# A change to a kernel

A Trainium2 kernel in Tile for eight cores. Each change is traced through the code before it is run; then its result is given, and at the end why.

## The inputs

From the reference program:

~~~python
D_MODEL = 2048
BATCH = 1
SEQ = 1024
DEPTH = 1
CTX_LEN = 256
GRID_W = 64
MIX_WIDTH = D_MODEL
POOL_WIDTH = MIX_WIDTH // 2
SSM_WIDTH = MIX_WIDTH - POOL_WIDTH
POOL_WINDOWS = (2, 4, 8, 16)
POOL_GROUPS = len(POOL_WINDOWS)
POOL_GROUP_W = POOL_WIDTH // POOL_GROUPS
SSM_GROUP_CH = 16
SSM_GROUPS = SSM_WIDTH // SSM_GROUP_CH
SSM_STATE = 64
DT_MIN = 1e-3
DT_MAX = 1e-1
EPS = 1e-6
kernel_name = "hybrid_pool_s5_prefix_dit_block"
_drawn_inputs = setup_float32
def setup_float32(seed: int = 0) -> dict:
    key = jax.random.key(0)
    k = jax.random.split(key, 24)
    nrm = jax.random.normal
    D, G, N, H = D_MODEL, SSM_GROUPS, SSM_STATE, SSM_GROUP_CH
    n_idx = jnp.arange(N, dtype=jnp.float32)
    return {
        "x": nrm(k[0], (BATCH, SEQ, D), jnp.float32),
        "c": nrm(k[1], (BATCH, D), jnp.float32),
        "ctx": nrm(k[2], (BATCH, CTX_LEN, D), jnp.float32),
        "c_ctx": nrm(k[3], (D,), jnp.float32),
        "ada_w": nrm(k[4], (DEPTH, D, 3 * D), jnp.float32) * (0.5 * D ** -0.5),
        "ada_b": 0.01 * nrm(k[5], (DEPTH, 3 * D), jnp.float32),
        "norm_g": 1.0 + 0.01 * nrm(k[6], (DEPTH, D), jnp.float32),
        "in_w": nrm(k[7], (DEPTH, D, 2 * MIX_WIDTH), jnp.float32) * D ** -0.5,
        "pool_w": nrm(k[8], (DEPTH, POOL_GROUPS, POOL_GROUP_W, POOL_GROUP_W), jnp.float32) * POOL_GROUP_W ** -0.5,
        "pool_scale": 1.0 + 0.1 * nrm(k[9], (DEPTH, POOL_WIDTH), jnp.float32),
        "s5_lam_re": -0.5 + 0.01 * nrm(k[10], (DEPTH, 2, G, N), jnp.float32),
        "s5_lam_im": jnp.pi * n_idx + 0.01 * nrm(k[11], (DEPTH, 2, G, N), jnp.float32),
        "s5_log_dt": jax.random.uniform(k[12], (DEPTH, 2, G), jnp.float32,
                                        minval=math.log(DT_MIN), maxval=math.log(DT_MAX)),
        "s5_b_re": nrm(k[13], (DEPTH, 2, G, N, H), jnp.float32) * (2 * H) ** -0.5,
        "s5_b_im": nrm(k[14], (DEPTH, 2, G, N, H), jnp.float32) * (2 * H) ** -0.5,
        "s5_c_re": nrm(k[15], (DEPTH, 2, G, H, N), jnp.float32) * N ** -0.5,
        "s5_c_im": nrm(k[16], (DEPTH, 2, G, H, N), jnp.float32) * N ** -0.5,
        "s5_d": nrm(k[17], (DEPTH, SSM_WIDTH), jnp.float32),
        "glu_w": nrm(k[18], (DEPTH, SSM_WIDTH, 2 * SSM_WIDTH), jnp.float32) * SSM_WIDTH ** -0.5,
        "glu_b": 0.01 * nrm(k[19], (DEPTH, 2 * SSM_WIDTH), jnp.float32),
        "out_w": nrm(k[20], (DEPTH, MIX_WIDTH, D), jnp.float32) * MIX_WIDTH ** -0.5,
        "final_g": 1.0 + 0.01 * nrm(k[21], (D,), jnp.float32),
    }
def setup_float32(seed=0):
    import zlib
    import numpy as np
    out = dict(_drawn_inputs(seed))
    spreads = {}
    factors = {'ctx': 64.0,
     'c_ctx': 64.0,
     'ada_b': 8.0,
     'norm_g': 31.402,
     'pool_scale': 4.068,
     's5_lam_re': 64.0,
     's5_lam_im': 54.392,
     's5_log_dt': 64.0,
     's5_b_re': 64.0,
     's5_b_im': 64.0,
     's5_c_re': 64.0,
     's5_c_im': 64.0,
     'glu_b': 64.0,
     'final_g': 29.898}
    for name, (base, spread) in spreads.items():
        noise = np.random.default_rng([zlib.crc32(name.encode()), seed]).standard_normal(out[name].shape)
        drawn = base * np.exp(spread * noise) if base else spread * noise
        out[name] = __import__('jax').numpy.asarray(drawn.astype(out[name].dtype))
    for name, factor in factors.items():
        out[name] = (out[name] * factor).astype(out[name].dtype)
    return out
def setup_inputs():
    return {k: jnp.asarray(v).astype(jnp.bfloat16) for k, v in setup_float32(0).items()}
~~~

## The kernel

This version passes the check below. Parts that the changes do not touch are left out, as marked.

~~~python
import math
import ml_dtypes
import numpy as np
import concourse.bass as bass
import concourse.tile as tile
from concourse import mybir
from concourse.replica_groups import get_dma_mask_from_physical, logical_to_physical_core_id, CoreAddress
BF = mybir.dt.bfloat16
F32 = mybir.dt.float32
ACT = mybir.ActivationFunctionType
OP = mybir.AluOpType
GROUPS = [list(range(8))]
EPS = 1e-6
MAGIC = 12582912.0
TWO_PI = 6.2831845
def input_shard_spec():
    A = ("core_a", "core_b", "hbm")
    return {
        "x": (None, A, None),
        "ctx": (None, A, None),
        "c": (None, A),
        "c_ctx": (A,),
        "ada_w": (None, A, None),
        "s5_lam_re": (None, None, A, None),
        "s5_lam_im": (None, None, A, None),
        "s5_log_dt": (None, None, A),
        "s5_b_re": (None, None, A, None, None),
        "s5_b_im": (None, None, A, None, None),
        "s5_c_re": (None, None, A, None, None),
        "s5_c_im": (None, None, A, None, None),
        "s5_d": (None, A),
        "out_w": (None, None, A),
    }
def _route(arm, r):
    peer = logical_to_physical_core_id(arm.logical - arm.logical % 8 + r, 0)
    a = CoreAddress.from_physical(peer)
    return a.pnc, a.rid, get_dma_mask_from_physical(arm.pa.phys, peer)
def _engines(arm, r):
    src = logical_to_physical_core_id(arm.logical - arm.logical % 8 + r, 0)
    return bin(get_dma_mask_from_physical(src, arm.pa.phys)).count("1")
def _per_core():
    band = np.zeros((8, 128, 3, 128), np.float32)
# ... lines 43 to 45 left out
        def near(a):
            return (a[None, :] - h <= a[:, None]) & (a[:, None] < a[None, :] + h)
        def cnt(a, n):
            return (np.clip(a + h, 0, n) - np.clip(a - h, 0, n))[None, :]
# ... lines 50 to 53 left out
SHARE = {
    "adaS": "A0", "adaG": "A0", "bpa0": "A0", "adaH": "A1", "bpa1": "A1",
    "w_ps": "W0", "bsaP0": "W0", "w_zz": "W1", "bsaP1": "W1",
    "xa0": "X0", "xa1": "X1", "xa2": "X2", "xa3": "X3",
    "ca": "CA", "ow": "CA", "cn": "CN", "gw": "CN",
    "rt": "R0", "w1": "R0", "v": "R0", "rtu": "R1", "w2": "R1", "m0": "M0", "Vt": "M0", "m1": "M1", "hs": "M1",
    "Qx": "QX", "Qcr": "QC0", "y_sb": "YS", "zt0": "XN", "zt1": "XN", "mA": "QC0", "Qci": "QC1", "zA": "QC1", "DD": "DD", "bp": "DD", "hct": "QT",
    "u_sb": "US", "zs0": "US", "ucT": "UC", "zs1": "UC", "QT": "QT", "xres": "QT", "xr": "XR", "fin": "XR",
    "yT0": "xt0", "yT1": "xt1", "sgm": "xt2", "yg": "xt3", "junk": "J", "m0p": "J", "cr": "CR", "m1p": "XN", "pw": "CR", "xn": "XN", "upc": "A1",
}
ENG = mybir.EngineType
def kernel(tc, ins, outs):
    with tc.manual_schedule(engines={ENG.PE, ENG.Pool, ENG.SP, ENG.DVE, ENG.Activation}):
        _body(tc, ins, outs)
def _body(tc, ins, outs):
    nc = tc.nc
    V, S, G, PE, SY = nc.vector, nc.scalar, nc.gpsimd, nc.tensor, nc.sync
# ... lines 71 to 74 left out
    table = np.concatenate([eq, ep, np.ones((128, 1)), np.full((128, 1), 8.0)], 1).astype(np.float32)
    table_d = nc.inline_tensor(table, "table_c")
    iota_d = nc.inline_tensor(np.tile(np.arange(160), (128, 1)).astype(np.float32), "iota_c")
    ident_d = nc.inline_tensor(np.eye(128).astype(ml_dtypes.bfloat16), "ident_c")
    band_d = nc.inline_tensor(_per_core().astype(ml_dtypes.bfloat16), "band_c")
    with tc.sbuf_pool(name="sb", bufs=1) as sb, tc.psum_pool(name="ps", bufs=8) as pp:
        def T(shape, dt, name, tag=None):
            return sb.tile(shape, dt, name=name, tag=tag or SHARE.get(name, name))
        def edge(inst, dep, kind):
            tc.add_manual_dep(inst.ins, dep.ins.name, mybir.DependencyInfo(kind, mybir.DependencyReason.DATA), reason="issue order")
            return inst
        def after(inst, dep):
            return edge(inst, dep, mybir.DependencyClass.Sync)
        def bank(name, dt=F32):
            return pp.tile([128, 512 if dt == F32 else 1024], dt, name=name, tag="bank")
        xr = T([128, 2048], BF, "xr")
        cr = T([32, 2048], BF, "cr")
        cv = T([128, 2, 2], BF, "cv")
        etab = T([128, 18], F32, "etab")
        iota = T([128, 160], F32, "iota")
        shifts = T([128, 384], BF, "shifts")
        ident = shifts[:, 128:256]
        rowsA = T([40, 128], BF, "rowsA")
        rowsB = T([48, 128], BF, "rowsB")
        ldt = T([8, 2], BF, "ldt")
        adaS = T([128, 2, 2048], BF, "adaS")
        adaH = T([128, 2, 2048], BF, "adaH")
        w_ps = T([128, 16, 2, 128], BF, "w_ps")
        w_zz = T([128, 2, 16, 128], BF, "w_zz")
        w_z = [w_zz[:, z] for z in range(2)]
        Br = T([128, 8, 16], BF, "Br")
        Bi = T([128, 8, 16], BF, "Bi")
        crow = T([128, 2, 128], BF, "crow")
        drow = T([128, 128], BF, "drow")
        ones = T([128, 128], BF, "ones")
        one = T([128, 1], F32, "one")
        hpi = T([128, 1], F32, "hpi")
        warm = T([128, 1], F32, "warm")
        Qxt = T([128, 2, 8, 15, 16], BF, "Qx")
        Qx = [Qxt[:, 0], Qxt[:, 1]]
        xaf = [T([128, 4128], BF, f"xa{j}") for j in range(4)]
        xa = [t[:, 0:4096].rearrange("p (r f) -> p r f", r=8) for t in xaf]
        aw = ins["ada_w"][0].rearrange("(k p) c -> p k c", p=128)
        iw = ins["in_w"][0].rearrange("(k p) c -> p k c", p=128)
        S.dma_start(out=cv[:, :, 0], in_=ins["c"][0].rearrange("(k p) -> p k", p=128))
        S.dma_start(out=cv[:, :, 1], in_=ins["c_ctx"][:].rearrange("(k p) -> p k", p=128))
        SY.dma_start(out=xr[:], in_=ins["x"][0])
        G.memset(one[:], 1.0)
        G.memset(rowsA[:], 0.0)
        G.memset(shifts[:, 0:128], 0.0)
        G.memset(shifts[:, 256:384], 0.0)
        SY.dma_start(out=ident, in_=ident_d[:])
        SY.dma_start(out=rowsA[0:8, :].rearrange("g (d n) -> g d n", d=2), in_=ins["s5_lam_re"][0].rearrange("d g n -> g d n"))
        SY.dma_start(out=rowsA[8:16, :].rearrange("g (d n) -> g d n", d=2), in_=ins["s5_lam_im"][0].rearrange("d g n -> g d n"))
        SY.dma_start(out=ldt[:], in_=ins["s5_log_dt"][0].rearrange("d g -> g d"))
        SY.dma_start(out=adaS[:], in_=aw[:, :, 2048:4096])
        SY.dma_start(out=etab[:], in_=table_d[:])
        SY.dma_start(out=adaH[:], in_=aw[:, :, 0:2048])
        SY.dma_start(out=rowsB[0:16, :], in_=ins["norm_g"][0].rearrange("(j p) -> j p", p=128))
        SY.dma_start(out=rowsB[16:48, :], in_=ins["ada_b"][0, 0:4096].rearrange("(j p) -> j p", p=128))
        pid = SY.partition_id()
        G.memset(ones[:], 1.0)
        for t in xaf:
            G.memset(t[:, 4096:4128], 0.0)
        S.activation(out=warm[:], in_=one[:], func=ACT.Sqrt)
        V.memset(hpi[:], math.pi / 2)
        def square_sum(src, n, name):
            junk = T([128, 2048], BF, "junk")
            ss = T([128, 1], F32, name + "_ss")
            S.activation(out=junk[0:n, :], in_=src, func=ACT.Square, accum_out=ss[0:n, :])
            return ss
        def inv_rms(ss, n, name):
            rin = T([128, 1], F32, name + "_rin")
            V.tensor_scalar(out=rin[0:n, :], in0=ss[0:n, :], scalar1=1.0 / 2048, scalar2=EPS, op0=OP.mult, op1=OP.add)
            S.sqrt(out=rin[0:n, :], in_=rin[0:n, :])
            V.reciprocal(out=rin[0:n, :], in_=rin[0:n, :])
            return rin
        V.tensor_copy(out=rowsA[32:40, :].rearrange("g (d n) -> g d n", d=2), in_=ldt[:].unsqueeze(2).broadcast_to([8, 2, 64]))
        b = bank("colp", BF)
        PE.transpose(b[:, 0:40], rowsA[:], ident[0:40, 0:40])
        cols = T([128, 40], F32, "cols")
        V.tensor_copy(out=cols[:], in_=b[:, 0:40])
        xn = T([128, 2048], BF, "xn")
        cn = T([32, 2048], BF, "cn")
        rin = inv_rms(square_sum(xr[:], 128, "rx"), 128, "rx")
        th = T([128, 4], F32, "th")
        cvf = cv[:].rearrange("p a b -> p (a b)")
        S.activation(out=th[:], in_=cvf, func=ACT.Tanh, scale=0.5)
        lre, lim, ldc = cols[:, 0:8], cols[:, 8:16], cols[:, 32:40]
        dt = T([128, 8], F32, "dt")
        S.activation(out=dt[:], in_=ldc, func=ACT.Exp)
        for h in range(4):
            V.tensor_scalar(out=xn[:, 512 * h:512 * h + 512], in0=xr[:, 512 * h:512 * h + 512], scalar1=rin[:], scalar2=None, op0=OP.mult)
        xt = [T([128, 16, 4, 8], BF, f"xt{j}") for j in range(4)]
        ct = T([128, 16, 32], BF, "ct")
        ca = T([128, 8, 16, 32], BF, "ca")
        xtp = []
        for j in range(4):
            b = bank(f"xtp{j}", BF)
            for q in range(4):
                PE.transpose(b[:, 128 * q:128 * q + 128], xn[:, 128 * (4 * j + q):128 * (4 * j + q) + 128], ident)
            xtp.append(b)
        def xt_copy(e, j):
            return e(out=xt[j][:].rearrange("p c k e -> p k c e"), in_=xtp[j][:, 0:512].rearrange("p (k c e) -> p k c e", k=4, c=16))
        xt_copy(S.copy, 0)
        V.tensor_scalar(out=th[:], in0=th[:], scalar1=1.0, scalar2=0.5, op0=OP.add, op1=OP.mult)
        sc = T([128, 2, 2], BF, "sc")
        V.tensor_tensor(out=sc[:].rearrange("p a b -> p (a b)"), in0=th[:], in1=cvf, op=OP.mult)
        ar = T([128, 8], F32, "ar")
        rho = T([128, 8], F32, "rho")
        V.tensor_tensor(out=ar[:], in0=lre, in1=dt[:], op=OP.mult)
        V.tensor_tensor(out=rho[:], in0=lim, in1=dt[:], op=OP.mult)
# ... lines 187 to 189 left out
        tmp8 = T([128, 8], F32, "tmp8")
        eb = etab[:].unsqueeze(1).broadcast_to([128, 8, 18])
        V.tensor_tensor(out=mag[:], in0=ar[:].unsqueeze(2).broadcast_to([128, 8, 18]), in1=eb, op=OP.mult)
        V.tensor_scalar(out=rho[:], in0=rho[:], scalar1=1.0 / (2.0 * math.pi), scalar2=None, op0=OP.mult)
        def frac(eng, out, in_, tmp):
            eng.tensor_scalar(out=tmp, in0=in_, scalar1=MAGIC, scalar2=MAGIC, op0=OP.add, op1=OP.subtract)
            eng.tensor_tensor(out=out, in0=in_, in1=tmp, op=OP.subtract)
        S.activation(out=mag[:], in_=mag[:], func=ACT.Exp)
        frac(V, rho[:], rho[:], tmp8[:])
        V.tensor_tensor(out=ang[:], in0=rho[:].unsqueeze(2).broadcast_to([128, 8, 18]), in1=eb, op=OP.mult)
        frac(V, ang[:], ang[:], tmpa[:])
        absa = T([128, 8, 18], F32, "absa")
        V.scalar_tensor_tensor(out=absa[:], in0=ang[:], scalar=0.25, in1=ang[:], op0=OP.is_gt, op1=OP.subtract)
        shp = T([128, 64], F32, "shp")
        def ada(src, i):
            b = bank(f"ada{i}")
            first = None
            for j in range(16):
                for k in range(2):
                    m = PE.matmul(b[:, 2 * j:2 * j + 2], src[:, k, 128 * j:128 * j + 128], sc[:, k], start=k == 0, stop=k == 1)
                    first = first or m
            return b, first
        def load_ps(j, dep):
            ks = slice(4 * j, 4 * j + 4)
            for w in range(2):
                d = SY.dma_start(out=w_ps[:, ks, w], in_=iw[:, ks, bass.ds(pid * 128 + 1024 * w, 128)])
                if w == 0 and dep is not None:
                    after(d, dep)
        bS, _ = ada(adaS, 0)
        bH, mH = ada(adaH, 1)
        load_ps(0, mH)
        load_ps(1, None)
        SY.dma_start(out=cr[:], in_=ins["ctx"][0])
        V.tensor_copy(out=shp[:, 0:32], in_=bS[:, 0:32])
        sg = T([128, 8, 64], F32, "sg")
        Are = T([128, 8, 18], F32, "Are")
        Aim = T([128, 8, 18], F32, "Aim")
        S.activation(out=Aim[:], in_=ang[:], func=ACT.Sin, scale=TWO_PI)
        S.activation(out=Are[:], in_=absa[:], func=ACT.Sin, scale=-TWO_PI, bias=hpi[:])
        S.copy(out=shp[:, 32:64], in_=bH[:, 0:32])
        S.activation(out=warm[:], in_=one[:], func=ACT.Sqrt)
        V.tensor_tensor(out=Are[:], in0=Are[:], in1=mag[:], op=OP.mult)
        V.tensor_tensor(out=Aim[:], in0=Aim[:], in1=mag[:], op=OP.mult)
        den = T([128, 8], F32, "den")
        t0 = T([128, 8], F32, "t0")
        t1 = T([128, 8], F32, "t1")
        t2 = T([128, 8], F32, "t2")
        fr = T([128, 8], F32, "fr")
        fi = T([128, 8], F32, "fi")
        V.tensor_tensor(out=den[:], in0=lre, in1=lre, op=OP.mult)
        V.tensor_tensor(out=t0[:], in0=lim, in1=lim, op=OP.mult)
        V.tensor_tensor(out=den[:], in0=den[:], in1=t0[:], op=OP.add)
        V.reciprocal(out=den[:], in_=den[:])
        V.tensor_scalar(out=t0[:], in0=Are[:, :, 16], scalar1=-1.0, scalar2=None, op0=OP.add)
        V.tensor_tensor(out=t1[:], in0=t0[:], in1=lre, op=OP.mult)
        V.tensor_tensor(out=t2[:], in0=Aim[:, :, 16], in1=lim, op=OP.mult)
        V.tensor_tensor(out=t1[:], in0=t1[:], in1=t2[:], op=OP.add)
        V.tensor_tensor(out=fr[:], in0=t1[:], in1=den[:], op=OP.mult)
        V.tensor_tensor(out=t1[:], in0=Aim[:, :, 16], in1=lre, op=OP.mult)
        V.tensor_tensor(out=t2[:], in0=t0[:], in1=lim, op=OP.mult)
        V.tensor_tensor(out=t1[:], in0=t1[:], in1=t2[:], op=OP.subtract)
        V.tensor_tensor(out=fi[:], in0=t1[:], in1=den[:], op=OP.mult)
# ... lines 252 to 255 left out
        b = bank("colb", BF)
        PE.transpose(b[:, 0:48], rowsB[:], ident[0:48, 0:48])
        colb = T([128, 48], F32, "colb")
        V.tensor_copy(out=colb[:], in_=b[:, 0:48])
        b = bank("spin")
        for _ in range(9):
            PE.matmul(b[:], ident, xn[:, 0:512], start=True, stop=True)
        Cr = T([128, 8, 16], BF, "Cr")
        Ci = T([128, 8, 16], BF, "Ci")
        nCi = T([128, 8, 16], BF, "nCi")
        mod = T([128, 2, 16, 2], F32, "mod")
        rt = T([128, 8, 160], F32, "rt")
        rtu = T([128, 8, 160], F32, "rtu")
        CT = T([128, 8, 160], BF, "CT")
        ST = T([128, 8, 160], BF, "ST")
        DD = T([128, 8, 16], BF, "DD")
# ... lines 272 to 280 left out
        def outer(e, ta, tb, out, A0, B0, A1, B1, op):
            def ex(a):
                return a.unsqueeze(3).broadcast_to(s4)
            def bx(x):
                return x.unsqueeze(2).broadcast_to(s4)
            e.tensor_tensor(out=ta, in0=ex(A0), in1=bx(B0), op=OP.mult)
            e.tensor_tensor(out=tb, in0=ex(A1), in1=bx(B1), op=OP.mult)
            yield None
            yield e.tensor_tensor(out=out, in0=ta, in1=tb, op=op)
        def xchg(outs_, ins_, sem, pattern, gather):
            cc_.remote_dma_broadcast_einops(outs_, ins_, remote_sem=sem, **{"repeat" if gather else "rearrange": pattern})
            cc_.wait_inc(sem, 16, acquire=[outs_])
        def xkv(k):
            return xa[k // 4].rearrange("p r (c k e) -> p k (r c) e", k=4, e=8)[:, k % 4]
        def modulate(j, n=4, s=0):
            for k in range(4 * j + s, 4 * j + n):
                V.tensor_scalar(out=xkv(k), in0=xkv(k), scalar1=mod[:, 0, k, 0:1], scalar2=mod[:, 1, k, 0:1], op0=OP.mult, op1=OP.add)
        ups = [bank(f"ups{h}") for h in range(4)]
        def proj(j, n=4, s=0):
            for k in range(4 * j + s, 4 * j + n):
                xv = xkv(k)
                for e in range(8):
                    PE.matmul(ups[e // 2][:, 256 * (e % 2):256 * (e % 2) + 256], xv[:, :, e], w_ps[:, k].rearrange("p a b -> p (a b)"), start=k == 0 and e % 2 == 0, stop=k == 15 and e % 2 == 1)
        def spread(i):
            S.copy(out=Qx[i][0:64, :, 0:8], in_=Qc[i][0:64])
            S.copy(out=Qx[i][64:128, :, 7:15], in_=Qc[i][64:128])
        with tc.collective(replica_groups=GROUPS, shared_outs=[sg[:], ca[:]] + xa, sems=6) as cc_:
            def xgather(j):
                xchg(xa[j], xt[j][:].rearrange("p c k e -> p (c k e)"), cc_.sems[2 + j], "R p f -> S p R f", True)
            xgather(0)
            xchg(sg[:], shp[:], cc_.sems[0], "R p f -> S p R f", True)
            G.memset(Qxt[:].rearrange("p a b c d -> p (a b c d)").bitcast(F32), 0.0)
            for d in range(2):
                G.dma_start(out=Br[64 * d:64 * d + 64], in_=ins["s5_b_re"][0, d].rearrange("g n c -> n g c"))
                G.dma_start(out=Bi[64 * d:64 * d + 64], in_=ins["s5_b_im"][0, d].rearrange("g n c -> n g c"))
            gcol, adab = colb[:, 0:16], colb[:, 16:48]
            V.tensor_reduce(out=mod[:].rearrange("p i a b -> p (i a b)"), in_=sg[:].rearrange("p r f -> p f r"), axis=mybir.AxisListType.X, op=OP.add)
            V.tensor_tensor(out=mod[:, 0], in0=mod[:, 0], in1=adab[:, 16:32].unsqueeze(2).broadcast_to([128, 16, 2]), op=OP.add)
            V.tensor_tensor(out=mod[:, 1], in0=mod[:, 1], in1=adab[:, 0:16].unsqueeze(2).broadcast_to([128, 16, 2]), op=OP.add)
            V.scalar_tensor_tensor(out=mod[:, 0], in0=mod[:, 0], scalar=1.0, in1=gcol.unsqueeze(2).broadcast_to([128, 16, 2]), op0=OP.add, op1=OP.mult)
            def mod_t(j, k):
                a = dict(out=xt[j][:, :, k], in_=xtp[j][:, 128 * k:128 * k + 128].rearrange("p (c e) -> p c e", e=8))
                sv, bv = mod[:, 0, 4 * j + k, 0:1], mod[:, 1, 4 * j + k, 0:1]
                return S.activation(func=ACT.Identity, scale=sv, bias=bv, **a)
            for j in range(1, 4):
                for k in range(4):
                    m = mod_t(j, k)
                    if k == 3 and j < 3:
                        load_ps(j + 1, m)
                        if j == 1:
                            SY.dma_start(out=iota[:], in_=iota_d[:])
                xgather(j)
                if j == 1:
                    for i, nm in enumerate(("s5_c_re", "s5_c_im")):
                        G.dma_start(out=crow[:, i].rearrange("p (d n) -> p d n", d=2), in_=ins[nm][0].rearrange("d g h n -> (g h) d n"))
                    G.dma_start(out=drow[:], in_=ins["s5_d"][0].partition_broadcast(128))
            modulate(0)
            proj(0)
            frb, fib = fr[:].unsqueeze(2).broadcast_to(s3), fi[:].unsqueeze(2).broadcast_to(s3)
            V.tensor_tensor(out=bbr[:], in0=Br[:], in1=frb, op=OP.mult)
            V.tensor_tensor(out=u0[:], in0=Bi[:], in1=fib, op=OP.mult)
            V.tensor_tensor(out=bbr[:], in0=bbr[:], in1=u0[:], op=OP.subtract)
            V.tensor_tensor(out=bbi[:], in0=Bi[:], in1=frb, op=OP.mult)
            V.tensor_tensor(out=u0[:], in0=Br[:], in1=fib, op=OP.mult)
            V.tensor_tensor(out=bbi[:], in0=bbi[:], in1=u0[:], op=OP.add)
            c_ss = square_sum(cr[:], 32, "rc")
            qr = outer(V, m0[:], m1[:], Qc[0][:], eQr, bbr[:], eQi, bbi[:], OP.subtract)
            next(qr)
            cin = T([128, 1], F32, "rc_rin")
            V.tensor_scalar(out=cin[0:32, :], in0=c_ss[0:32, :], scalar1=1.0 / 2048, scalar2=EPS, op0=OP.mult, op1=OP.add)
            S.sqrt(out=cin[0:32, :], in_=cin[0:32, :])
            next(qr)
            V.reciprocal(out=cin[0:32, :], in_=cin[0:32, :])
            V.tensor_scalar(out=cn[:], in0=cr[:], scalar1=cin[0:32, :], scalar2=None, op0=OP.mult)
            proj(1)
            b = bank("ctp", BF)
            for q in range(16):
                PE.transpose(b[:, 32 * q:32 * q + 32], cn[:, 128 * q:128 * q + 128], ident[0:32, 0:32])
            cs = [128, 16, 32]
            hct = T(cs, F32, "hct")
            V.tensor_tensor(out=hct[:], in0=b[:, 0:512].rearrange("p (a b) -> p a b", a=16), in1=mod[:, 0, :, 1:2].broadcast_to(cs), op=OP.mult)
            ctl = V.tensor_tensor(out=ct[:], in0=hct[:], in1=mod[:, 1, :, 1:2].broadcast_to(cs), op=OP.add)
            spread(0)
            qi = outer(G, m0p[:], m1p[:], Qc[1][:], eQr, bbi[:], eQi, bbr[:], OP.add)
            next(qi)
            next(qi)
            xchg(ca[:], ct[:], cc_.sems[1], "R p k t -> S p R k t", True)
            G.tensor_tensor(out=rt[:], in0=ang[:, :, 17:18].broadcast_to([128, 8, 160]), in1=iota[:].unsqueeze(1).broadcast_to([128, 8, 160]), op=OP.mult)
            proj(2, 3)
            b = bank("crowp", BF)
            for i in range(2):
                PE.transpose(b[:, 128 * i:128 * i + 128], crow[:, i], ident)
            V.tensor_copy(out=Cr[:].rearrange("p a b -> p (a b)"), in_=b[:, 0:128])
            V.tensor_copy(out=Ci[:].rearrange("p a b -> p (a b)"), in_=b[:, 128:256])
            V.tensor_scalar(out=nCi[:], in0=Ci[:], scalar1=-1.0, scalar2=None, op0=OP.mult)
            V.tensor_copy(out=R8[:], in_=mag[:, :, 17:18].broadcast_to([128, 8, 160]))
            proj(2, 4, 3)
        G.memset(R8[:, :, 0:1], 0.0)
        G.tensor_tensor(out=DD[:], in0=ident[:, 112:128].unsqueeze(1).broadcast_to([128, 8, 16]), in1=drow[:].rearrange("p (g h) -> p g h", g=8), op=OP.mult)
        for Z in (outer(G, m0p[:], m1p[:], Pm[0][:], ePr, Cr[:], ePi, Ci[:], OP.subtract),
                  outer(G, m0p[:], m1p[:], Pm[1][:], ePr, nCi[:], ePi, Cr[:], OP.subtract)):
# ... lines 382 to 385 left out
        V.scalar_tensor_tensor(out=rtu[:], in0=rt[:], scalar=0.25, in1=rt[:], op0=OP.is_gt, op1=OP.subtract)
        S.activation(out=ST[:], in_=rt[:], func=ACT.Sin, scale=TWO_PI)
        S.activation(out=CT[:], in_=rtu[:], func=ACT.Sin, scale=-TWO_PI, bias=hpi[:])
        QT = T([128, 8, 2, 128], BF, "QT")
        for gh in range(2):
            b = bank(f"qtp{gh}", BF)
            for g4 in range(4):
                for i in range(2):
                    o = (g4 * 2 + i) * 128
                    PE.transpose(b[:, o:o + 128], Qc[i][:, 4 * gh + g4].rearrange("p k c -> p (k c)"), ident)
            V.tensor_copy(out=QT[:, 4 * gh:4 * gh + 4].rearrange("p a b c -> p (a b c)"), in_=b[:])
        hc = ca
        proj(3, 2)
        ucp = bank("ucp")
        for k in range(16):
            PE.matmul(ucp[:, 0:256], w_ps[:, k, 1], hc[:, :, k], start=k == 0, stop=k == 15)
        uc = T([128, 8, 32], BF, "uc")
        S.copy(out=uc[:].rearrange("p e (r c) -> p r c e", r=8), in_=ucp[:, 0:256].rearrange("p (r c e) -> p r c e", r=8, e=8))
        proj(3, 3, 2)
        b = bank("uctp", BF)
        for e in range(8):
            PE.transpose(b[0:32, 128 * e:128 * e + 128], uc[:, e], ident)
        ucT = T([32, 8, 8, 16], BF, "ucT")
        V.tensor_copy(out=ucT[:].rearrange("p g k c -> p k g c"), in_=b[0:32, :].rearrange("p (k g c) -> p k g c", k=8, g=8))
        proj(3, 4, 3)
        U = T([128, 8, 160], BF, "U")
        b2 = bank("uctp2", BF)
        for g in range(8):
            PE.transpose(b2[:, 32 * g:32 * g + 32], ucT[:, g].rearrange("p k c -> p (k c)"), ident[0:32, 0:32])
        lag = bank("lag")
        D = T([128, 2, 128], BF, "D")
        def lags(gs_):
            for g in gs_:
                for part, m in ((0, 128), (1, 112)):
                    o = 128 * part + 16 * g
                    for i in range(2):
                        lw = Qx[i][:, g].rearrange("p e c -> p (e c)")[:, 128 * part:128 * part + m]
                        PE.matmul(lag[0:m, o:o + 16], lw, (Cr, nCi)[i][:, g], start=i == 0, stop=i == 1 and part == 1)
                    if part == 0:
                        PE.matmul(lag[:, o:o + 16], ident, DD[:, g], start=False, stop=True)
# ... lines 426 to 430 left out
        S.copy(out=U[:, :, 0:32], in_=b2[:, 0:256].rearrange("p (g c) -> p g c", g=8))
# ... lines 432 to 441 left out
        V.tensor_copy(out=U[:, 0:4, 32:160], in_=b[:, 0:512].rearrange("p (g c) -> p g c", g=4))
        S.copy(out=U[:, 4:8, 32:160], in_=b[:, 512:1024].rearrange("p (g c) -> p g c", g=4))
# ... lines 444 to 448 left out
        fgb = T([128, 256], BF, "fgb")
        pw = T([128, 4, 2, 256], BF, "pw")
        ow = T([128, 16, 256], BF, "ow")
# ... lines 452 to 455 left out
        SY.dma_start(out=band[:].rearrange("p a b -> p (a b)"), in_=band_d[bass.ds(pid, 1)].squeeze(0))
        SY.dma_start(out=rows2[0:16, :], in_=ins["ada_b"][0, 4096:6144].rearrange("(j p) -> j p", p=128))
        SY.dma_start(out=rows2[16:24, :], in_=ins["pool_scale"][0].rearrange("(j p) -> j p", p=128))
        for y in range(2):
            SY.dma_start(out=rows2[24 + 4 * y:28 + 4 * y, :], in_=ins["glu_b"][0, 1024 * y:1024 * y + 1024].rearrange("(j p) -> j p", p=128)[bass.ds(pid, 1), :].broadcast_to([4, 128]))
        SY.dma_start(out=adaG[:], in_=aw[:, :, 4096:6144])
        for y in range(2):
            SY.dma_start(out=gw[:, :, y], in_=ins["glu_w"][0].rearrange("(k p) c -> p k c", p=128)[:, :, bass.ds(pid * 128 + 1024 * y, 128)])
        SY.dma_start(out=pw[:], in_=ins["pool_w"][0].rearrange("q (i p) c -> p q i c", p=128))
        SY.dma_start(out=ow[:], in_=ins["out_w"][0].rearrange("(k p) c -> p k c", p=128))
        SY.dma_start(out=fgb[:], in_=ins["final_g"][bass.ds(pid * 256, 256)].partition_broadcast(128))
        Vt = T([128, 2, 8, 160], BF, "Vt")
        R8v = R8[:].rearrange("p a b -> p (a b)")
        def summaries(gh):
            for g in range(4 * gh, 4 * gh + 4):
                b = bank(f"vps{g}")
                for i in range(2):
                    o = 160 * i
                    PE.matmul(b[0:64, o:o + 160], QT[:, g, i, 0:64], U[:, g, :], start=True, stop=True)
                    PE.matmul(b[64:128, o:o + 32], QT[:, g, i, 64:128], U[:, g, 31::-1], start=True, stop=True)
                    PE.matmul(b[64:128, o + 32:o + 160], QT[:, g, i, 64:128], U[:, g, 159:31:-1], start=True, stop=True)
                (V.tensor_copy if g in (1, 3) else S.copy)(out=Vt[:, :, g, :], in_=b[:, 0:320].rearrange("p (i c) -> p i c", i=2))
# ... lines 478 to 481 left out
        def half4(gh):
            return slice(4 * gh, 4 * gh + 4)
        def rotate(src, gh, e, parts):
            q = half4(gh)
            for p in parts:
                if p == 0:
                    e.tensor_tensor(out=w1[:, :, q], in0=src[:, :, q], in1=CT[:, q].unsqueeze(1).broadcast_to([128, 2, 4, 160]), op=OP.mult)
                else:
                    e.tensor_tensor(out=w2[:, p - 1, q], in0=src[:, 2 - p, q], in1=ST[:, q], op=OP.mult)
        def pre_add(gh):
            q = half4(gh)
            V.tensor_tensor(out=w1[:, 0, q], in0=w1[:, 0, q], in1=w2[:, 0, q], op=OP.add)
            V.tensor_tensor(out=w1[:, 1, q], in0=w1[:, 1, q], in1=w2[:, 1, q], op=OP.subtract)
        def scan(gh):
            q = half4(gh)
            for i in range(2):
                V.tensor_tensor_scan(out=gs[:, i, q].rearrange("p a b -> p (a b)"), data0=R8v[:, 640 * gh:640 * gh + 640],
                                     data1=w1[:, i, q].rearrange("p a b -> p (a b)"), initial=0.0, op0=OP.mult, op1=OP.add)
        def states(gh):
            q = half4(gh)
            for i, op in ((0, OP.subtract), (1, OP.add)):
                V.tensor_tensor(out=hs[0:64, i, q], in0=w1[0:64, i, q, 31:159], in1=w2[0:64, i, q, 31:159], op=op)
                V.tensor_tensor(out=hs[64:128, i, q], in0=w1[64:128, i, q, 158:30:-1], in1=w2[64:128, i, q, 158:30:-1], op=op)
        y_sb = T([128, 8, 8, 16], BF, "y_sb")
        def readout(gh):
            b = bank(f"yps{gh}")
            n = 0
            for g4 in range(4):
                g = 4 * gh + g4
                o = b[:, 128 * g4:128 * g4 + 128]
                for lw, rw in ((U[:, g, 32:160], TT[:, :, g]), (hs[:, 0, g], Pm[0][:, g].rearrange("p k c -> p (k c)")), (hs[:, 1, g], Pm[1][:, g].rearrange("p k c -> p (k c)"))):
                    PE.matmul(o, lw, rw, start=n == 0, stop=n == 11)
                    n += 1
            S.activation(out=y_sb[:, :, 4 * gh:4 * gh + 4, :].rearrange("p k g h -> p g k h"),
                         in_=b[:].rearrange("p (g k h) -> p g k h", g=4, k=8), func=ACT.Gelu_apprx_tanh)
        zs = [T([128, 1024], BF, f"zs{z}") for z in range(2)]
        def z_part(z, ks=range(16), acc=None):
            acc = acc or [bank(f"zp{z}{h}") for h in range(2)]
            for k in ks:
                for h in range(2):
                    PE.matmul(acc[h][:], w_z[z][:, k], xkv(k)[:, 64 * h:64 * h + 64], start=k == 0, stop=k == 15)
            return acc
        def z_silu(z, acc):
            zt = T([128, 2, 512], F32, f"zt{z}")
            for h in range(2):
                S.activation(out=zt[:, h], in_=acc[h][:], func=ACT.Tanh, scale=0.5)
                V.scalar_tensor_tensor(out=zs[z][:, 512 * h:512 * h + 512], in0=zt[:, h], scalar=1.0, in1=acc[h][:], op0=OP.add, op1=OP.mult)
# ... lines 529 to 541 left out
        S.copy(out=D[:, 0], in_=lag[:, 0:128])
        S.copy(out=D[0:112, 1], in_=lag[0:112, 128:256])
# ... lines 544 to 551 left out
        TT = T([128, 8, 8, 16], BF, "TT")
# ... lines 553 to 564 left out
        S.copy(out=rsT, in_=b[:])
# ... lines 566 to 579 left out
        S.copy(out=gp[:], in_=b[:, 0:16])
# ... lines 581 to 583 left out
        S.copy(out=cols2[:], in_=b[:, 0:32])
        hb = T([128, 1], F32, "hb")
        S.mul(out=hb[:], in_=cols2[:, 28:29], mul=0.5)
        S.activation(out=warm[:], in_=one[:], func=ACT.Gelu_apprx_tanh)
        gg = T([128, 8, 16], F32, "gg")
        xres = T([128, 8, 256], BF, "xres")
# ... lines 590 to 593 left out
        with tc.collective(replica_groups=GROUPS, shared_outs=[zA[:], xres[:], gg[:], mA[:]] + [t[:] for t in ya + bpa], sems=8) as cc_:
# ... lines 595 to 599 left out
            del z0p
            xchg(zA[:], zs[0][:].rearrange("p (s t) -> p s t", s=8), cc_.sems[0], "R p S t -> S p R t", False)
            readout(1)
            readout(0)
# ... lines 604 to 606 left out
            for e in range(8):
                PE.transpose(b[:, 128 * e:128 * e + 128], y_sb[:, e].rearrange("p g h -> p (g h)"), ident)
            for h in range(2):
                (V.tensor_copy if h else S.copy)(out=yT[h][:].rearrange("p (c e) -> p e c", e=8), in_=b[:].rearrange("p (e c) -> p e c", e=8)[:, :, 64 * h:64 * h + 64])
            for h in range(2):
                xchg(ya[h][:], yT[h][:], cc_.sems[4 + h], "R p f -> S p R f", True)
            bp = T([128, 8, 128], BF, "bp")
            pbk = [bank(f"pbk{h}") for h in range(2)]
# ... lines 615 to 621 left out
            for h in range(2):
                xchg(bpa[h][:], bp[:, 4 * h:4 * h + 4], cc_.sems[6 + h], "R p k t -> S p R k t", True)
        gcl = T([128, 16], F32, "gcl")
        V.tensor_reduce(out=gcl[:], in_=gg[:].rearrange("p r f -> p f r"), axis=mybir.AxisListType.X, op=OP.add)
        V.tensor_tensor(out=gcl[:], in0=gcl[:], in1=cols2[:, 0:16], op=OP.add)
        vpid = nc.s_assert_within(V.partition_id(), min_val=0, max_val=7)
        gdg = T([128, 2, 128], BF, "gdg")
        for i in range(2):
            V.tensor_scalar(out=gdg[:, i], in0=ident, scalar1=gcl[:, bass.ds(2 * vpid + i, 1)], scalar2=None, op0=OP.mult)
        z_part(1, range(3, 16), z1p)
        z_silu(1, z1p)
        del z1p
        b = bank("gbc")
        PE.matmul(b[:, 0:256], ones[:], gdg[:].rearrange("p a b -> p (a b)"), start=True, stop=True)
        gbc = T([128, 2, 256], BF, "gbc_sb")
        V.tensor_scalar(out=gbc[:, 0], in0=b[:, 0:256], scalar1=0.5, scalar2=None, op0=OP.mult)
        V.tensor_scalar(out=gbc[:, 1], in0=b[:, 0:256], scalar1=0.25, scalar2=None, op0=OP.mult)
        for h in range(2):
            V.tensor_tensor(out=ow[:, 8 * h:8 * h + 8], in0=ow[:, 8 * h:8 * h + 8], in1=gbc[:, h:h + 1].broadcast_to([128, 8, 256]), op=OP.mult)
        recv = [t[:].rearrange("p (i r f) -> p i r f", i=2, r=8) for t in xaf]
        fin = T([128, 8, 258], BF, "fin")
        v = T([128, 4, 256], F32, "v")
        vj = T([128, 256], BF, "vj")
        sst = T([128, 8], F32, "sst")
        eps = T([128, 1], F32, "eps")
        V.memset(eps[:], EPS)
        ops = {}
        def out_mm(r, ks):
            if r not in ops:
                ops[r] = bank(f"ops{r}")
            b = ops[r]
            for k in ks:
                lw = bpa[k // 4][:, r, k % 4] if k < 8 else bsa[r // 2][:, k - 8, 128 * (r % 2):128 * (r % 2) + 128]
                PE.matmul(b[:, 0:256], lw, ow[:, k], start=k == 0, stop=k == 15)
        def out_block(r):
            b = ops.pop(r)
            vr = v[:, r % 4]
            V.tensor_tensor(out=vr, in0=b[:, 0:256], in1=xres[:, r], op=OP.add)
            S.activation(out=vj[:], in_=vr, func=ACT.Square, accum_out=sst[:, r:r + 1])
            S.copy(out=fin[:, r, 256:257], in_=sst[:, r:r + 1])
            S.activation(out=fin[:, r, 257:258], in_=fin[:, r, 256:257], func=ACT.Identity, scale=-1.0, bias=sst[:, r:r + 1])
            G.tensor_tensor(out=fin[:, r, 0:256], in0=vr, in1=fgb[:], op=OP.mult)
        def send(r):
            rv = recv[r // 2][:, r % 2]
            for arm in tc.SwitchCoreId([mybir.EngineType.Pool], n=128):
                pnc, rid, mask = _route(arm, 0)
                cc_.remote_dma(rv[:, arm.logical % 8], fin[:, r], remote_sem=cc_.sems[r], pid=pnc, routing_id=rid, dma_engine_mask=mask)
                if arm.logical % 8 == 0:
                    cc_.wait_inc(cc_.sems[r], sum(_engines(arm, c) for c in range(8)), acquire=[rv])
        rs = T([128, 8], F32, "rs")
        def finish(r):
            rv = recv[r // 2][:, r % 2]
            o = rs[:, r:r + 1]
            V.tensor_reduce(out=o, in_=rv[:, :, 256:258], axis=mybir.AxisListType.XY, op=OP.add)
            S.activation(out=o, in_=o, func=ACT.Sqrt, scale=1.0 / 2048, bias=eps[:])
        def scale(r):
            rv = recv[r // 2][:, r % 2]
            V.reciprocal(out=rs[:, r:r + 1], in_=rs[:, r:r + 1])
            n = 2 if r == 7 else 1
            for h in range(n):
                c = slice(8 // n * h, 8 // n * (h + 1))
                V.tensor_scalar(out=rv[:, c, 0:256], in0=rv[:, c, 0:256], scalar1=rs[:, r:r + 1], scalar2=None, op0=OP.mult)
                for arm in tc.SwitchCoreId([ENG.SP], n=128):
                    if arm.logical % 8 == 0:
                        SY.dma_start(out=outs[0][0, 128 * r:128 * r + 128].rearrange("t (q f) -> t q f", q=8)[:, c], in_=rv[:, c, 0:256])
        bs = [T([128, 256], BF, f"bs{q}") for q in range(4)]
        bsaP = [T([128, 2, 8, 256], BF, f"bsaP{i}") for i in range(2)]
        bsa = [bsaP[q // 2][:, q % 2] for q in range(4)]
        for rv in recv:
            G.memset(rv[:, :, :, 256:258], 1.0)
        with tc.collective(replica_groups=GROUPS, shared_outs=bsa + recv, sems=12) as cc_:
            for h in range(2):
                gb = [bank(f"glu{h}{y}") for y in range(2)]
# ... lines 695 to 698 left out
                yg = T([128, 512], BF, "yg")
                S.activation(out=sgm[:], in_=gb[1][:], func=ACT.Tanh, scale=0.5, bias=hb[:])
                V.scalar_tensor_tensor(out=yg[:], in0=gb[0][:], scalar=cols2[:, 24:25], in1=zs[1][:, 512 * h:512 * h + 512], op0=OP.add, op1=OP.mult)
                for q in range(2):
                    V.scalar_tensor_tensor(out=bs[2 * h + q][:], in0=sgm[:, 256 * q:256 * q + 256], scalar=1.0, in1=yg[:, 256 * q:256 * q + 256], op0=OP.add, op1=OP.mult)
                    xchg(bsa[2 * h + q], bs[2 * h + q][:], cc_.sems[8 + 2 * h + q], "R p f -> S p R f", True)
            S.activation(out=warm[:], in_=one[:], func=ACT.Sqrt)
            for r in range(8):
                if 2 < r < 7:
                    finish(r - 2)
                if r == 0:
                    out_mm(0, range(8))
                    out_mm(1, range(8))
                out_mm(r, range(8 if r < 2 else 0, 16))
                out_block(r)
                send(r)
                if 2 < r:
                    scale(r - 2)
                if r == 6:
                    finish(5)
                for e in {2: [0], 7: [6, 7]}.get(r, []):
                    finish(e)
                    scale(e)
~~~

## The check

Each version is built for the chip and then run in the instruction-level simulator with its race detector on. The run must end, and the outputs must be finite and agree with the reference within bounds. A version can fail by a data race, a semaphore race, a deadlock, NaN or inf, wrong values, a read of memory that it has not written, or a refusal by the build. The simulator fills memory that was never written with NaN and refuses most reads of bytes that still belong to an earlier tile. Tile gives a tile its slot at its first write; tiles of one tag take their slots in the order in which the code first writes them, while other ready work may be reordered; a deadlock over slots is found when the kernel is built.

## Change 1, to the kernel above

~~~diff
--- before.py
+++ after.py
@@ -11,6 +11,7 @@
 OP = mybir.AluOpType
 GROUPS = [list(range(8))]
 EPS = 1e-6
+RMS = 2048.0 ** -0.5
 MAGIC = 12582912.0
 TWO_PI = 6.2831845
 def input_shard_spec():
@@ -109,6 +110,7 @@
         ones = T([128, 128], BF, "ones")
         one = T([128, 1], F32, "one")
         hpi = T([128, 1], F32, "hpi")
+        eps = T([128, 1], F32, "eps")
         warm = T([128, 1], F32, "warm")
         Qxt = T([128, 2, 8, 15, 16], BF, "Qx")
         Qx = [Qxt[:, 0], Qxt[:, 1]]
@@ -119,34 +121,34 @@
         S.dma_start(out=cv[:, :, 0], in_=ins["c"][0].rearrange("(k p) -> p k", p=128))
         S.dma_start(out=cv[:, :, 1], in_=ins["c_ctx"][:].rearrange("(k p) -> p k", p=128))
         SY.dma_start(out=xr[:], in_=ins["x"][0])
+        G.memset(rowsA[:], 0.0)
         G.memset(one[:], 1.0)
-        G.memset(rowsA[:], 0.0)
-        G.memset(shifts[:, 0:128], 0.0)
-        G.memset(shifts[:, 256:384], 0.0)
         SY.dma_start(out=ident, in_=ident_d[:])
-        SY.dma_start(out=rowsA[0:8, :].rearrange("g (d n) -> g d n", d=2), in_=ins["s5_lam_re"][0].rearrange("d g n -> g d n"))
-        SY.dma_start(out=rowsA[8:16, :].rearrange("g (d n) -> g d n", d=2), in_=ins["s5_lam_im"][0].rearrange("d g n -> g d n"))
-        SY.dma_start(out=ldt[:], in_=ins["s5_log_dt"][0].rearrange("d g -> g d"))
         SY.dma_start(out=adaS[:], in_=aw[:, :, 2048:4096])
-        SY.dma_start(out=etab[:], in_=table_d[:])
+        S.dma_start(out=rowsA[0:8, :].rearrange("g (d n) -> g d n", d=2), in_=ins["s5_lam_re"][0].rearrange("d g n -> g d n"))
+        S.dma_start(out=rowsA[8:16, :].rearrange("g (d n) -> g d n", d=2), in_=ins["s5_lam_im"][0].rearrange("d g n -> g d n"))
+        G.dma_start(out=ldt[:], in_=ins["s5_log_dt"][0].rearrange("d g -> g d"))
+        G.dma_start(out=etab[:], in_=table_d[:])
         SY.dma_start(out=adaH[:], in_=aw[:, :, 0:2048])
         SY.dma_start(out=rowsB[0:16, :], in_=ins["norm_g"][0].rearrange("(j p) -> j p", p=128))
         SY.dma_start(out=rowsB[16:48, :], in_=ins["ada_b"][0, 0:4096].rearrange("(j p) -> j p", p=128))
+        G.memset(shifts[:, 0:128], 0.0)
+        G.memset(shifts[:, 256:384], 0.0)
         pid = SY.partition_id()
         G.memset(ones[:], 1.0)
         for t in xaf:
             G.memset(t[:, 4096:4128], 0.0)
         S.activation(out=warm[:], in_=one[:], func=ACT.Sqrt)
         V.memset(hpi[:], math.pi / 2)
+        V.memset(eps[:], EPS)
         def square_sum(src, n, name):
             junk = T([128, 2048], BF, "junk")
             ss = T([128, 1], F32, name + "_ss")
-            S.activation(out=junk[0:n, :], in_=src, func=ACT.Square, accum_out=ss[0:n, :])
+            S.activation(out=junk[0:n, :], in_=src, func=ACT.Square, scale=RMS, accum_out=ss[0:n, :])
             return ss
         def inv_rms(ss, n, name):
             rin = T([128, 1], F32, name + "_rin")
-            V.tensor_scalar(out=rin[0:n, :], in0=ss[0:n, :], scalar1=1.0 / 2048, scalar2=EPS, op0=OP.mult, op1=OP.add)
-            S.sqrt(out=rin[0:n, :], in_=rin[0:n, :])
+            S.activation(out=rin[0:n, :], in_=ss[0:n, :], func=ACT.Sqrt, bias=eps[0:n, :])
             V.reciprocal(out=rin[0:n, :], in_=rin[0:n, :])
             return rin
         V.tensor_copy(out=rowsA[32:40, :].rearrange("g (d n) -> g d n", d=2), in_=ldt[:].unsqueeze(2).broadcast_to([8, 2, 64]))
@@ -219,7 +221,6 @@
         bH, mH = ada(adaH, 1)
         load_ps(0, mH)
         load_ps(1, None)
-        SY.dma_start(out=cr[:], in_=ins["ctx"][0])
         V.tensor_copy(out=shp[:, 0:32], in_=bS[:, 0:32])
         sg = T([128, 8, 64], F32, "sg")
         Are = T([128, 8, 18], F32, "Are")
@@ -227,6 +228,7 @@
         S.activation(out=Aim[:], in_=ang[:], func=ACT.Sin, scale=TWO_PI)
         S.activation(out=Are[:], in_=absa[:], func=ACT.Sin, scale=-TWO_PI, bias=hpi[:])
         S.copy(out=shp[:, 32:64], in_=bH[:, 0:32])
+        xt_copy(S.copy, 1)
         S.activation(out=warm[:], in_=one[:], func=ACT.Sqrt)
         V.tensor_tensor(out=Are[:], in0=Are[:], in1=mag[:], op=OP.mult)
         V.tensor_tensor(out=Aim[:], in0=Aim[:], in1=mag[:], op=OP.mult)
@@ -309,6 +311,7 @@
                 xchg(xa[j], xt[j][:].rearrange("p c k e -> p (c k e)"), cc_.sems[2 + j], "R p f -> S p R f", True)
             xgather(0)
             xchg(sg[:], shp[:], cc_.sems[0], "R p f -> S p R f", True)
+            xgather(1)
             G.memset(Qxt[:].rearrange("p a b c d -> p (a b c d)").bitcast(F32), 0.0)
             for d in range(2):
                 G.dma_start(out=Br[64 * d:64 * d + 64], in_=ins["s5_b_re"][0, d].rearrange("g n c -> n g c"))
@@ -317,20 +320,21 @@
             V.tensor_reduce(out=mod[:].rearrange("p i a b -> p (i a b)"), in_=sg[:].rearrange("p r f -> p f r"), axis=mybir.AxisListType.X, op=OP.add)
             V.tensor_tensor(out=mod[:, 0], in0=mod[:, 0], in1=adab[:, 16:32].unsqueeze(2).broadcast_to([128, 16, 2]), op=OP.add)
             V.tensor_tensor(out=mod[:, 1], in0=mod[:, 1], in1=adab[:, 0:16].unsqueeze(2).broadcast_to([128, 16, 2]), op=OP.add)
-            V.scalar_tensor_tensor(out=mod[:, 0], in0=mod[:, 0], scalar=1.0, in1=gcol.unsqueeze(2).broadcast_to([128, 16, 2]), op0=OP.add, op1=OP.mult)
+            mlast = V.scalar_tensor_tensor(out=mod[:, 0], in0=mod[:, 0], scalar=1.0, in1=gcol.unsqueeze(2).broadcast_to([128, 16, 2]), op0=OP.add, op1=OP.mult)
             def mod_t(j, k):
                 a = dict(out=xt[j][:, :, k], in_=xtp[j][:, 128 * k:128 * k + 128].rearrange("p (c e) -> p c e", e=8))
                 sv, bv = mod[:, 0, 4 * j + k, 0:1], mod[:, 1, 4 * j + k, 0:1]
                 return S.activation(func=ACT.Identity, scale=sv, bias=bv, **a)
-            for j in range(1, 4):
+            load_ps(2, mlast)
+            SY.dma_start(out=cr[:], in_=ins["ctx"][0])
+            SY.dma_start(out=iota[:], in_=iota_d[:])
+            for j in range(2, 4):
                 for k in range(4):
                     m = mod_t(j, k)
-                    if k == 3 and j < 3:
-                        load_ps(j + 1, m)
-                        if j == 1:
-                            SY.dma_start(out=iota[:], in_=iota_d[:])
+                if j == 2:
+                    load_ps(3, m)
                 xgather(j)
-                if j == 1:
+                if j == 2:
                     for i, nm in enumerate(("s5_c_re", "s5_c_im")):
                         G.dma_start(out=crow[:, i].rearrange("p (d n) -> p d n", d=2), in_=ins[nm][0].rearrange("d g h n -> (g h) d n"))
                     G.dma_start(out=drow[:], in_=ins["s5_d"][0].partition_broadcast(128))
@@ -343,16 +347,17 @@
             V.tensor_tensor(out=bbi[:], in0=Bi[:], in1=frb, op=OP.mult)
             V.tensor_tensor(out=u0[:], in0=Br[:], in1=fib, op=OP.mult)
             V.tensor_tensor(out=bbi[:], in0=bbi[:], in1=u0[:], op=OP.add)
+            modulate(1, 2)
+            for k in (6, 7):
+                S.activation(out=xkv(k), in_=xkv(k), func=ACT.Identity, scale=mod[:, 0, k, 0:1], bias=mod[:, 1, k, 0:1])
             c_ss = square_sum(cr[:], 32, "rc")
             qr = outer(V, m0[:], m1[:], Qc[0][:], eQr, bbr[:], eQi, bbi[:], OP.subtract)
             next(qr)
-            cin = T([128, 1], F32, "rc_rin")
-            V.tensor_scalar(out=cin[0:32, :], in0=c_ss[0:32, :], scalar1=1.0 / 2048, scalar2=EPS, op0=OP.mult, op1=OP.add)
-            S.sqrt(out=cin[0:32, :], in_=cin[0:32, :])
             next(qr)
-            V.reciprocal(out=cin[0:32, :], in_=cin[0:32, :])
+            cin = inv_rms(c_ss, 32, "rc")
             V.tensor_scalar(out=cn[:], in0=cr[:], scalar1=cin[0:32, :], scalar2=None, op0=OP.mult)
             proj(1)
+            proj(2, 1)
             b = bank("ctp", BF)
             for q in range(16):
                 PE.transpose(b[:, 32 * q:32 * q + 32], cn[:, 128 * q:128 * q + 128], ident[0:32, 0:32])
@@ -366,7 +371,7 @@
             next(qi)
             xchg(ca[:], ct[:], cc_.sems[1], "R p k t -> S p R k t", True)
             G.tensor_tensor(out=rt[:], in0=ang[:, :, 17:18].broadcast_to([128, 8, 160]), in1=iota[:].unsqueeze(1).broadcast_to([128, 8, 160]), op=OP.mult)
-            proj(2, 3)
+            proj(2, 3, 1)
             b = bank("crowp", BF)
             for i in range(2):
                 PE.transpose(b[:, 128 * i:128 * i + 128], crow[:, i], ident)
@@ -642,38 +647,42 @@
         fin = T([128, 8, 258], BF, "fin")
         v = T([128, 4, 256], F32, "v")
         vj = T([128, 256], BF, "vj")
-        sst = T([128, 8], F32, "sst")
-        eps = T([128, 1], F32, "eps")
-        V.memset(eps[:], EPS)
+        finf = fin[:].rearrange("p r f -> p (r f)").bitcast(F32)
+        recf = [t[:].bitcast(F32).rearrange("p (i r f) -> p i r f", i=2, r=8) for t in xaf]
         ops = {}
         def out_mm(r, ks):
-            if r not in ops:
+            new = r not in ops
+            if new:
                 ops[r] = bank(f"ops{r}")
             b = ops[r]
+            if r == 7:
+                PE.matmul(b[:, 0:256], ident, xres[:, r], start=True, stop=False)
+                new = False
             for k in ks:
                 lw = bpa[k // 4][:, r, k % 4] if k < 8 else bsa[r // 2][:, k - 8, 128 * (r % 2):128 * (r % 2) + 128]
-                PE.matmul(b[:, 0:256], lw, ow[:, k], start=k == 0, stop=k == 15)
+                PE.matmul(b[:, 0:256], lw, ow[:, k], start=new and k == 0, stop=k == 15)
         def out_block(r):
             b = ops.pop(r)
-            vr = v[:, r % 4]
-            V.tensor_tensor(out=vr, in0=b[:, 0:256], in1=xres[:, r], op=OP.add)
-            S.activation(out=vj[:], in_=vr, func=ACT.Square, accum_out=sst[:, r:r + 1])
-            S.copy(out=fin[:, r, 256:257], in_=sst[:, r:r + 1])
-            S.activation(out=fin[:, r, 257:258], in_=fin[:, r, 256:257], func=ACT.Identity, scale=-1.0, bias=sst[:, r:r + 1])
-            G.tensor_tensor(out=fin[:, r, 0:256], in0=vr, in1=fgb[:], op=OP.mult)
+            if r == 7:
+                vr = b[:, 0:256]
+            else:
+                vr = v[:, r % 4]
+                V.tensor_tensor(out=vr, in0=b[:, 0:256], in1=xres[:, r], op=OP.add)
+            S.activation(out=vj[:], in_=vr, func=ACT.Square, scale=RMS, accum_out=finf[:, 129 * r + 128:129 * r + 129])
+            (V if r == 7 else G).tensor_tensor(out=fin[:, r, 0:256], in0=vr, in1=fgb[:], op=OP.mult)
         def send(r):
             rv = recv[r // 2][:, r % 2]
             for arm in tc.SwitchCoreId([mybir.EngineType.Pool], n=128):
                 pnc, rid, mask = _route(arm, 0)
-                cc_.remote_dma(rv[:, arm.logical % 8], fin[:, r], remote_sem=cc_.sems[r], pid=pnc, routing_id=rid, dma_engine_mask=mask)
+                cc_.remote_dma(recf[r // 2][:, r % 2, arm.logical % 8], finf[:, 129 * r:129 * r + 129], remote_sem=cc_.sems[r], pid=pnc, routing_id=rid, dma_engine_mask=mask)
                 if arm.logical % 8 == 0:
                     cc_.wait_inc(cc_.sems[r], sum(_engines(arm, c) for c in range(8)), acquire=[rv])
         rs = T([128, 8], F32, "rs")
         def finish(r):
             rv = recv[r // 2][:, r % 2]
             o = rs[:, r:r + 1]
-            V.tensor_reduce(out=o, in_=rv[:, :, 256:258], axis=mybir.AxisListType.XY, op=OP.add)
-            S.activation(out=o, in_=o, func=ACT.Sqrt, scale=1.0 / 2048, bias=eps[:])
+            V.tensor_reduce(out=o, in_=recf[r // 2][:, r % 2, :, 128], axis=mybir.AxisListType.X, op=OP.add)
+            S.activation(out=o, in_=o, func=ACT.Sqrt, bias=eps[:])
         def scale(r):
             rv = recv[r // 2][:, r % 2]
             V.reciprocal(out=rs[:, r:r + 1], in_=rs[:, r:r + 1])
~~~

### Trace

1. The diff, hunk by hunk.
   - `RMS` is a new constant.
   - `eps` [128,1] F32 moves from the tail to the top.
   - The startup memsets and small loads are reordered; the lam rows go to `S`, `ldt` and `etab` to `G`. `square_sum` scales by RMS, and `inv_rms` becomes one Sqrt with `bias=eps`.
   - The `cr` load moves into the collective.
   - `xt_copy(S.copy, 1)` fills `xt1` unmodulated.
   - `xgather(1)` (semaphore 3) moves ahead of `mod`.
   - `mlast` gates `load_ps(2)`; the loop runs j=2,3.
   - `modulate(1, 2)` and two ScalarE modulations are added, `cin` comes from `inv_rms`, and proj(2) is split 1/2/1.
   - The tail drops `sst`, adds `finf` and `recf`, puts the r=7 residual on PE, and sends F32 words.

2. Startup. `G.memset(rowsA[:], 0.0)` comes before both lam loads in the code, and overlapping writes of one tile are ordered by Tile. Rows 16:32 stay zero, and rows 32:40 come from `V.tensor_copy(... in_=ldt...)`. The transpose into `colp` reads all 40 rows, each written. The two moved `shifts` memsets touch columns 0:128 and 256:384, not `ident`. The GpSimd loads of `ldt` (BF to BF) and `etab` (F32 to F32) do not cast and are plain copies.

3. Normalisation. Is the mean formed once? Square of x·2048^-0.5 accumulates sum(x²)/2048. `S.activation(out=rin[0:n, :], in_=ss[0:n, :], func=ACT.Sqrt, bias=eps[0:n, :])` adds EPS with no further scale. `V.memset(eps[:], EPS)` stands before the first call. The ScalarE page gives func(scale*in+bias) with a per-partition bias, so the form is legal. For n=32, `cin` covers rows 0:32, and `cn` uses `cin[0:32, :]`. Closed.

4. Is every k modulated exactly once? k=0..3 use `modulate(0)`. For j=1, `xt_copy(S.copy, 1)` sends normalised values only; `modulate(1, 2)` runs range(4,6), and ScalarE takes 6 and 7. Values 8..15 are modulated by `mod_t(2, k)` and `mod_t(3, k)` before their gathers. All in-place writes to `xa[1]` precede `proj(1)` in the code, and `z_part` comes later still. The k slices are disjoint 8-element runs, so VectorE and ScalarE write different bytes. Each has scale and bias from `mod[:, :, k, 0:1]`, F32 [128,1].

5. Projection counts. `proj(1)` is 4..7, `proj(2, 1)` is 8, `proj(2, 3, 1)` is 9 and 10, and `proj(2, 4, 3)` is 11. `proj(3, 2)`, `proj(3, 3, 2)` and `proj(3, 4, 3)` give 12..15. Start occurs at k=0 and stop at k=15, unchanged. w_ps blocks: `load_ps(0)`, `load_ps(1)`, `load_ps(2, mlast)` and `load_ps(3, m)`, with `m` the k=3 activation of j=2. All four are loaded.

6. Could the reordered gathers close a cycle? `xgather(1)` needs `xt1`, written by ScalarE before the collective, from `xtp1`. `mod` needs `sg` and `colb`, whose `rowsB` loads precede the gated SP loads. SP then waits on `mlast`, and only afterwards issues `cr` and `iota`; their first printed readers, `square_sum(cr[:], 32, "rc")` and `G.tensor_tensor(out=rt[:]...)`, come after `mod`. PE's k=8 now precedes the `ctp` transposes and needs `xa[2]`, whose gather depends on `mod_t(2, k)` alone, on every core. `ca` is sent afterwards, so no core needs a peer's `ca` to send `xa[2]`. Semaphores: sg 0, ca 1, xa 2..5, each used once. No cycle in the printed lines.

7. Slots. `cr` is still first of tag CR, with `pw` later. `xtp[1]` loses its `mod_t` readers and frees its bank earlier; `ups0..3` and `ctp` keep their order. `junk` is still written twice before `m0p`. The `eps` tag is merely moved and `sst` vanishes, so space does not grow.

8. Word geometry of the tail. `fin` is 8×258 BF = 2064, so `finf` has 1032 F32 and 129 per r. Word 129r+128 is bytes 516r+512..515, i.e. bf16 columns 256:258 of block r. For r=0 it is word 128, for r=3 word 515, for r=7 word 1031, the last. All are 4-byte aligned. `xaf` has 4128 BF = 2064 F32 = 2×8×129, so `recf[..., 128]` lies on `recv[..., 256:258]`. The send copies 129 words, 516 bytes, as before. The two old bf16 parts become one exact F32.

9. Is every byte sent written? `accum_out=finf[...]` writes the last word, and the tensor_tensor writes 0:256. `send(r)` reads both after `out_block(r)`. Does the acquire cover the reader? `acquire=[rv]` names the whole [128,8,258] block, and `finish` reads word 128 of each of 8 rows inside those bytes. The reduce is over X on [128,8] into [128,1]. On the seven other cores `G.memset(rv[:, :, :, 256:258], 1.0)` leaves finite words of about 1.002. The factor 1/2048 is dropped in `finish` because the Square now has RMS; the eight partial sums add to the mean.

10. Start flags. r=0: first call new, k=0 starts; second call runs 8..15, not new. r=2..6: new, k=0 starts, k=15 stops. r=7: the identity matmul starts with stop=False, `new = False` makes k=0 accumulate on set bits, and k=15 stops. ident.T @ xres[:, 7] is [128,256], the residual exactly. `xres` was acquired in the previous collective.

11. Operands of r=7. `vr = b[:, 0:256]` lies in PSUM; GpSimd would be barred by the Trainium skill's PSUM page, but `(V if r == 7 else G)` picks VectorE, with one PSUM input and `fgb` in SBUF. Could ScalarE's Square and VectorE's multiply collide in that bank? The PSUM page says even two reads collide, yet Tile serialises two engines on one bank within a tensor. `U` is already evacuated by both engines from one bank. For r<7, `v[:, r % 4]` in SBUF remains the GpSimd source, so that engine never touches PSUM.

12. Weighing. `_per_core` and other omitted lines are not touched by the change. No printed line yields a fault. The riskiest access is the F32 view of `fin` and `xaf`, closed by 129·4 = 516 = 258·2 and by `acquire=[rv]` spanning it; next is the shared bank at r=7, closed by Tile's bank ordering. The forecast is that the version passes.

Verdict before the run: it passes the check (chance of passing: 88 in 100).

### Result

The version passed the check.

## Why change 1 passed

A near version produced NaN or inf:

~~~text
concourse.bass_interp.WorkerFailure: Worker process crashed during simulation: 1 (exit code 1), 2 (exit code 1), 3 (exit code 1), 5 (exit code 1), 6 (exit code 1), 7 (exit code 1)
Worker 1 raised bass_rust.NonfiniteError: fin_1152 has 3 nan elements, 0.009084302325581396%
(The other workers' errors are in this exception's `raised`, and on stderr.)
~~~

From that version to this one:

~~~diff
--- before.py
+++ after.py
@@ -675,5 +675,5 @@
             for arm in tc.SwitchCoreId([mybir.EngineType.Pool], n=128):
                 pnc, rid, mask = _route(arm, 0)
-                cc_.remote_dma(rv[:, arm.logical % 8], fin[:, r], remote_sem=cc_.sems[r], pid=pnc, routing_id=rid, dma_engine_mask=mask)
+                cc_.remote_dma(recf[r // 2][:, r % 2, arm.logical % 8], finf[:, 129 * r:129 * r + 129], remote_sem=cc_.sems[r], pid=pnc, routing_id=rid, dma_engine_mask=mask)
                 if arm.logical % 8 == 0:
                     cc_.wait_inc(cc_.sems[r], sum(_engines(arm, c) for c in range(8)), acquire=[rv])
~~~

The easiest place to break is the last two bf16 columns of each `fin` block. `accum_out=finf[:, 129 * r + 128:129 * r + 129]` now puts one F32 sum there, so those columns hold the halves of a word and are no longer bf16 numbers. The low half can be any 16-bit pattern, one with all exponent bits set among them, which reads as a bf16 NaN or inf.

The send keeps it right by moving words: `recf[r // 2][:, r % 2, arm.logical % 8], finf[:, 129 * r:129 * r + 129]`. `finish` reads the same word through `recf[..., 128]`, and the only bf16 reads of a received block, in `scale`, stop at column 256.

The near version differs only in that call, which named `fin[:, r]` and `rv[...]`. Its message says that `fin_1152` "has 3 nan elements, 0.009084302325581396%". Three over that share is 33024 = 128 × 258, exactly one bf16 `fin[:, r]` block. The message does not print the columns, but the low halves are all that is left: the passing version carries the same bytes, its `scale` reads columns 0:256 as bf16 into finite outputs, and the high half of a finite F32 keeps an exponent that is not all ones. The deciding rule, that finiteness is judged in the dtype by which an access names the bytes, is drawn from the message's count over bf16 elements together with the pass of the F32 form; the message does not state it. Both forms move 516 bytes per partition; that a chip's copy would carry them alike is not run.

The trace in hindsight. The forecast was right. Step 8 came nearest: it counted 129 words as 516 bytes and matched word 128 to columns 256:258. It closed on size and alignment alone, and did not ask what the F32 halves look like when read as bf16, which is the one thing the near version got wrong. The pass settles, for the simulator, the doubts of step 6 on a cycle, step 9 on the acquire and step 11 on the r=7 bank. Step 12 set the omitted lines aside because the change does not touch them, yet two remarks rest on them: step 10's that `xres` was acquired earlier, where only the `shared_outs` list naming it is printed, and step 11's on the bank behind `U`, whose allocation is left out.

To carry over. When a change stores in a bf16 tile, through a bitcast view, an F32 value whose halves can read as a bf16 NaN or inf, check that no later read of those bytes, copies and remote sends included, names them as bf16; equal byte counts are not enough for a checker that tests finiteness by dtype.
